# A change to a kernel

A Trainium2 kernel in raw Bass. Each change is traced through the code before it is run; then its result is given, and at the end why.

## The inputs

From the reference program:

~~~python
D_MODEL = 1024
BATCH = 1
SEQ = 1024
DEPTH = 1
EPS = 1e-6
GLA_HEADS = 4
GLA_DK = 48
GLA_DV = 96
GLA_GATE_RANK = 16
GLA_GATE_NORM = 16.0
GLA_CHUNK = 64
DSA_HEADS = 6
DSA_DH = 64
IDX_HEADS = 4
IDX_DIM = 32
TOPK_MAX = 256
QUERY_BLOCK = 128
POOL_GROUPS = 4
POOL_GC = 64
POOL_WINDOWS = (2, 4, 8, 16)
REL_BUCKETS = 32
REL_MAX_DIST = 128
GLA_W = GLA_HEADS * GLA_DV
DSA_W = DSA_HEADS * DSA_DH
POOL_W = POOL_GROUPS * POOL_GC
D_MIX = GLA_W + DSA_W + POOL_W
IN_SIZES = (
    GLA_HEADS * GLA_DK,
    GLA_HEADS * GLA_DK,
    GLA_W,
    GLA_GATE_RANK,
    GLA_W,
    DSA_W,
    DSA_W,
    DSA_W,
    DSA_W,
    IDX_HEADS * IDX_DIM,
    IDX_DIM,
    IDX_HEADS,
    POOL_W,
    POOL_W,
)
IN_COLS = sum(IN_SIZES)
DEPTH_2 = 2
PLE_DIM = 256
N_MIXERS = 2
N_FOX_LAYERS = (DEPTH_2 + 1) // 2
N_DIL_LAYERS = DEPTH_2 // 2
FOX_HEADS = 16
FOX_HEAD_DIM = D_MODEL // FOX_HEADS
FOX_WIDTH = FOX_HEADS * FOX_HEAD_DIM
FOX_IN = 4 * FOX_WIDTH + FOX_HEADS
RMS_EPS = 1e-6
def setup_inputs(seed=0):
    out = dict(first_inputs(seed))
    for name, value in second_inputs(seed + 1).items():
        if name != "x":
            out[name + "_2"] = value
    return out
def setup_inputs(seed=0):
    import zlib
    import numpy as np
    out = dict(_drawn_inputs(seed))
    spreads = {}
    factors = {'gla_gate_b': 4.31,
     'gla_norm_g': 3.595,
     'rel_bias': 8.0,
     'pool_scale': 2.77,
     'fox_norm_2': 8.0,
     'dil_norm_2': 8.0}
    for name, (base, spread) in spreads.items():
        noise = np.random.default_rng([zlib.crc32(name.encode()), seed]).standard_normal(out[name].shape)
        drawn = base * np.exp(spread * noise) if base else spread * noise
        out[name] = __import__('jax').numpy.asarray(drawn.astype(out[name].dtype))
    for name, factor in factors.items():
        out[name] = (out[name] * factor).astype(out[name].dtype)
    return out
~~~

## The kernel

This version passes the check below. Parts that the changes do not touch are left out, as marked.

~~~python
from contextlib import ExitStack
from itertools import product
import math
import numpy as np
import concourse.bass as bass
from concourse import mybir
F32 = mybir.dt.float32
F32R = mybir.dt.float32r
BF16 = mybir.dt.bfloat16
I32 = mybir.dt.int32
ALU = mybir.AluOpType
ACT = mybir.ActivationFunctionType
AX = mybir.AxisListType
P = 128
T = 1024
D = 1024
KB = D // P
NT = T // P
EPS = 1e-6
NEG = -1e30
GH, DK, DV, CH = 4, 48, 96, 64
# ... lines 22 to 25 left out
LARGE = 3e38
IDX_H, IDX_D = 4, 32
DIL_PATTERN = ((128, 1), (512, 4), (2048, 16))
DIL_CLASSES = 4
DIL_ROWS = P // DIL_CLASSES
# ... lines 31 to 33 left out
DIL_WIDTH = 6 * P
def dil_blocks(g, i):
    return min(2, i + 1) if g == 0 else 1 + i // 4
def dil_table(g, i):
    width = dil_blocks(g, i) * P
# ... lines 39 to 83 left out
    for _, _, _, width in steps:
# ... lines 85 to 96 left out
MIXER = dict(dsa=0, fox=1, dil=2)
LAST_ROW = (5, KB - 1, KB - 1)
PAIRS_BEFORE = dict(dsa=0, fox=3, dil=0)
STORES_BEFORE = dict(dsa=0, fox=2, dil=0)
LAST_BEFORE = dict(dsa=0, fox=NT, dil=0)
# ... lines 102 to 105 left out
ORDER = dict(dsa="TTTXT", fox="TTTXT", dil="TTTTTTTTXTXTX")
# ... lines 107 to 111 left out
def proj_units(kind, t):
    halves = 2 * len(ORDER[kind])
# ... lines 114 to 157 left out
PAIR_HALVES = ((0, 0), (0, 1), (1, 0), (1, 1), (2, 0), (2, 1), (3, 0), (4, 0), (3, 1), (4, 1))
def pair_units(kind, p, t):
    def unit(n, part=None):
        return (n // 2, n % 2, part)
    if kind == "fox":
# ... lines 163 to 172 left out
    at, lo, out = head * DV, 0, []
# ... lines 174 to 185 left out
    return p if kind == "dsa" else p % 2
def mask_offset(i):
    return P * (i * (i + 1) // 2)
def host_constants():
    q = np.arange(P)[:, None]
    out = {}
# ... lines 192 to 199 stand in the diff
    for (window, dil), width in zip(DIL_PATTERN, DIL_TABLE):
        x = np.arange(width)[None, :]
        if dil == 1:
            dist = row + P - x
        else:
            dist = DIL_CLASSES * (q % DIL_ROWS + DIL_SPAN - DIL_ROWS - x)
        ok = (dist >= 0) & (dist <= window) & (dist % dil == 0)
        cols.append(np.where(ok, dist, 1e30).astype(np.float32))
    out["c_dist"] = np.concatenate(cols, axis=1)
    out["c_slope"] = np.broadcast_to(-(2.0 ** (-8.0 * np.arange(1, 25) / 24.0)), (P, 24)).astype(np.float32).copy()
    rel = np.maximum(255 - np.arange(384), 0)
    relf = np.maximum(rel, 1).astype(np.float32)
    large = 16 + (np.log(relf / np.float32(16)) / np.float32(math.log(8.0)) * np.float32(16)).astype(np.int32)
    bucket = np.where(rel < 16, rel, np.minimum(large, 31))
    out["c_bucket"] = (np.arange(32)[:, None] == bucket[None, :]).astype(np.float32)
    j = np.arange(P)[:, None]
    i = np.arange(P)[None, :]
    out["c_chunk"] = ((j // CH == i // CH) & (j <= i)).astype(np.int32)
    out["c_keep"] = np.broadcast_to((np.arange(T) % CH != 0), (P, T)).astype(np.float32).copy()
    pool = np.zeros((P, 2, 17), np.float32)
    for g, w in enumerate((2, 4, 8, 16)):
        rows = slice((g % 2) * 64, (g % 2) * 64 + 64)
        pool[rows, g // 2, 0:16] = w / np.minimum(np.arange(16) + 1, w)
        pool[rows, g // 2, 16] = 1.0 / w
    out["c_pool"] = pool
    return out
def build(nc, a):
    ctx = ExitStack()
    with ctx:
        def sb(name, shape, dt=F32):
# ... lines 230 to 232 left out
        def sem(name):
            return ctx.enter_context(nc.semaphore(name))
# ... lines 235 to 244 left out
        diag = sb("diag", [P, P])
# ... lines 246 to 252 left out
        arena = sb("arena", [P, A_COLS])
        proj_all = ps("proj", [P, 1024])
        proj = [proj_all[:, 512 * n:512 * n + 512] for n in range(2)]
        score = ps("score", [P, 2, 1024])
# ... lines 257 to 262 left out
        cd = nc.dram_tensor("decay_scratch", [16, T], F32).ap()
        rd = nc.dram_tensor("bias_scratch", [6, 384], F32).ap()
        class Area:
            def __init__(self, tensor, at=0, end=A_COLS):
                self.t, self.at, self.end = tensor, at, end
            def line(self):
                self.at = -(-self.at // 32) * 32
            def take(self, n):
                r = self.t[:, self.at:self.at + n]
                self.at += n
                assert self.at <= self.end, (self.at, self.end)
                return r
        w_loaded = [sem("w_loaded0"), sem("w_loaded1")]
        w_hi_done = sem("w_hi_done")
        w_split = sem("w_split")
        w_hi_act = sem("w_hi_act")
        w_first = sem("w_first")
        ROW_HALVES = (slice(0, KB // 2), slice(KB // 2, KB))
        HI_BY_ACT = (0, 1, W_FOXF + 1, W_FOXF + 2, W_DIL + 1, W_DIL + 2)
        pass_done = [sem("pass_done0"), sem("pass_done1")]
        pass_free = [sem("pass_free0"), sem("pass_free1")]
        consts, gain_in, ones_in, rest_in = sem("consts"), sem("gain_in"), sem("ones_in"), sem("rest_in")
        eps_set = sem("eps_set")
# ... lines 286 to 289 left out
        def wait_pass(eng, s, p, per, local):
            if p * per + local <= 0:
                return
            eng.wait_ge(s, p * per + local)
# ... lines 294 to 297 left out
        def wview(ap):
            return ap.rearrange("(k p) c -> p k c", p=P)
        w_in = wview(a["w_in"][0])
        w_out = [wview(a["w_out"][0]), wview(a["fox_w_out_2"][0]), wview(a["dil_w_out_2"][0])]
        w_fox = wview(a["fox_w_in_2"][0])
        w_dil = wview(a["dil_w_in_2"][0])
        w_gate = [wview(a["ple_w_gate_2"][m]) for m in range(2)]
# ... lines 305 to 311 stand in the diff
        gv = F.take(3 * T).rearrange("p (t c) -> p t c", c=GH * DV)
        amask = F.take(P).bitcast(I32)
        intra = F.take(2 * P).rearrange("p (n c) -> p n c", n=2)
        kdN = F.take(2 * P).rearrange("p (n c) -> p n c", n=2)
        junk = F.take(DV)
        g_ms = F.take(2 * GH * NT)
        g_last = F.take(2 * 16)
# ... lines 319 to 373 left out
        FX = Area(arena)
        cB = [[FX.take(T) for _ in range(2)] for _ in range(2)]
        crow = FX.take(T)
        ctmp = FX.take(T)
        DL = Area(arena)
# ... lines 379 to 386 left out
        fields = dict(dsa=sparse,
                      fox=pair_area(FX, [crow, ctmp, FX.take(T), FX.take(T)]), dil=attention_area(DL, DIL_WIDTH))
# ... lines 389 to 404 left out
        spare = sets["fox"][1]
        nacc = (spare["q"][0], spare["k"][0])
        nsq = (spare["g"], fields["fox"]["e"])
# ... lines 408 to 420 left out
        def sems(prefix, names):
            return {n: sem(f"{prefix}_{n}") for n in names.split()}
        XIN = [sem(f"x_moved{t}") for t in range(NT)]
# ... lines 424 to 426 left out
        NF = sems("normf", "sq acc sum root r1 q rstd spread scaled hi lo back")
        NF["before"] = {}
        ND = dict(NF, before=dict(sq=4 * KB, acc=4 * (KB - 1), sum=2, root=4, rstd=2, spread=2, scaled=2 * KB, hi=2 * KB, lo=2 * KB))
        FIN = dict(N0, **sems("final", "gain out"))
        def later(eng, events, what, v):
            if v > 0:
                eng.wait_ge(events[what], events["before"].get(what, 0) + v)
        gains12 = sem("gains12")
        IX = sems("idx", "sc relu acc top sel bias biast biasd flip wi diag part first")
        GL = sems("gla", "in win keep last diff mmul lsig cum eb q k kdexp kd kdt kdn a am u su o oe "
                         "ms root rstd on ot gate y ysent pool pmm py z neg")
        PLE = dict(sems("ple", "in tr ev ph pl up t h"), before={})
        PL = [None, PLE, dict(PLE, before=dict(tr=2, ev=2, ph=2, pl=2, up=2 * KB, t=2 * KB, h=2 * KB, **{"in": 16}))]
        PAIR = sems("pair", "gate sdone sread pre mx edone inv rden tdone te pv y ysent yhi ylo bc mix")
        AT = dict(dsa=PAIR, fox=PAIR, dil=sems("dil", "gate sdone sread pre mx edone rden tdone te pv y ysent yhi ylo oev ot"))
        FC = sems("foxc", "x lsig cum sent")
        xsent = sem("xsent")
        xback = sem("xback")
# ... lines 445 to 451 stand in the diff
        def scores_read(eng, kind, p, q):
            S, before = AT[kind], PAIRS_BEFORE[kind]
            chunks = chunks_of(attention_steps(kind))
            starts = chunk_starts(chunks)
            if kind == "dsa":
                wait_pass(eng, S["sread"], before + p, starts[-1], q)
                return
            i = max([0] + [i for i in range(NT) if starts[i + 1] <= q])
            if q == 0 or starts[i + 1] == q:
                eng.wait_ge(S["mx"], 2 * NT * (before + p) + (2 * (i + 1) if q else 0))
            else:
                partial = [q_ for q_ in range(1, q + 1) if q_ not in starts]
                eng.wait_ge(fox_read, p * (starts[-1] - NT) + len(partial))
        block = ctx.enter_context(nc.Block())
        @block.sync
        def _(sp):
            def load(n, src, slot, cols=None):
                wait(sp, w_split, n - 1)
# ... lines 470 to 472 left out
                return sp.dma_start(dst, src)
            def whole(n, src, slot):
                load(n, src, slot).then_inc(w_loaded[slot], 16)
            def col(w, c):
                return w[:, :, c:c + P]
            def small_tables():
                for m in range(1, 5):
                    load_gain(sp, m).then_inc(rest_in, 16)
                sp.wait_ge(GL["z"], 3)
                for half in range(2):
                    sp.dma_start(gw2[96:112, :, 64 * half:64 * half + DK],
                                 a["gla_gate_w2"][0].rearrange("r (g u c) -> u r g c", u=2, c=DK)[half]).then_inc(GL["win"], 16)
                    sp.dma_start(gb[64 * half:64 * half + DK, :],
                                 a["gla_gate_b"][0].rearrange("(g u c) -> u c g", u=2, c=DK)[half],
                                 allow_slow_non_contiguous=True).then_inc(GL["win"], 16)
                for n in range(4):
                    rows = slice(64 * (n % 2), 64 * (n % 2) + 64)
                    sp.dma_start(pw[rows, n // 2, rows], a["pool_w"][0, n]).then_inc(GL["win"], 16)
                sp.dma_start(amask, a["c_chunk"]).then_inc(GL["keep"], 16)
                sp.wait_ge(N0["xs"], NT)
                sp.dma_start(keep, a["c_keep"]).then_inc(GL["keep"], 16)
                sp.dma_start(rb31, a["rel_bias"][31:32, :].broadcast_to([P, 6])).then_inc(GL["in"], 16)
                sp.dma_start(pscale, a["pool_scale"][0].rearrange("(b p) -> p b", p=P), allow_slow_non_contiguous=True).then_inc(GL["in"], 16)
                sp.dma_start(pfix, a["c_pool"]).then_inc(GL["in"], 16)
# ... lines 497 to 500 left out
            for t in (0, 2):
                sp.dma_start(xin[:, t], a["x"][0, t * P:(t + 1) * P, :]).then_inc(XIN[t], 16)
            sp.dma_start(bucket, a["c_bucket"]).then_inc(IX["bias"], 16)
            sp.dma_start(relb, a["rel_bias"]).then_inc(IX["bias"], 16)
            for t in (4, 6):
                sp.dma_start(xin[:, t], a["x"][0, t * P:(t + 1) * P, :]).then_inc(XIN[t], 16)
# ... lines 507 to 511 left out
            sp.dma_start(flip, a["c_flip"]).then_inc(IX["biasd"], 16)
            sp.wait_ge(IX["flip"], 1)
            sp.dma_start(rd, brow).then_inc(IX["biasd"], 16)
# ... lines 515 to 538 left out
            def finished_rows(kind, base):
                m = MIXER[kind]
                for half in range(2):
                    sp.wait_ge(pass_done[half], base + PASSES[kind] * len(ORDER[kind]) - (1 if kind == "dil" else 0))
                sp.wait_ge(AT[kind]["ysent"], 16 * (STORES_BEFORE[kind] + PASSES[kind] - 2))
                for j, k in enumerate(rows_before(m)[:6]):
                    sp.dma_start(act_lo[:, k].bitcast(F32), yd[k * P:(k + 1) * P, :]).then_inc(SPLIT[f"in{j // 2}"], 16)
            def late_row(kind):
                k = rows_before(MIXER[kind])[6]
                sp.wait_ge(AT[kind]["ysent"], 16 * (STORES_BEFORE[kind] + PASSES[kind] - 1))
                sp.dma_start(act_lo[:, k].bitcast(F32), yd[k * P:(k + 1) * P, :]).then_inc(SPLIT["late"], 16)
            def up_and_gate(m):
                for j in range(2):
                    out_block(m, j)
                if m == 1:
                    finished_rows("fox", C_FOX)
                    late_row("fox")
                else:
                    finished_rows("dil", C_DIL)
                    late_row("dil")
                    sp.wait_ge(AT["dil"]["sdone"], 2 * NT * (PASSES["dil"] - 1) + 1)
                    sp.dma_start(hT[:, :, :], xd).then_inc(xback, 16)
                for j in range(2, 4):
                    out_block(m, j)
                for b in range(2):
                    n = W_UP[m] + b
                    wait(sp, w_split, n - 1)
                    dst = w_raw[:, n % 2].rearrange("p k c -> p (k c)").rearrange("p (k c) -> p k c", k=2)
                    sp.dma_start(dst, w_up[m - 1][:, :, b * 512:(b + 1) * 512]).then_inc(w_loaded[n % 2], 16)
                for j in range(4, 8):
                    out_block(m, j)
                for j in range(8):
# ... lines 571 to 578 stand in the diff
                else:
                    if t == 2:
                        sp.wait_ge(GL["ysent"], 16 * 5)
                        finished_rows("dsa", C_DSA)
                    if t == 4:
                        late_row("dsa")
                    sp.wait_ge(N0["raw"], 2 * (t - 2) + 2)
                sp.dma_start(xagain[t % 2], a["x"][0, t * P:(t + 1) * P, :]).then_inc(XIN[t], 16)
# ... lines 587 to 598 left out
            for t in range(NT):
                sp.wait_ge(FIN["out"], t + 1)
                sp.dma_start(a["out"][0, t * P:(t + 1) * P, :], xout[t % 4]).then_inc(XIN[t % 4], 16)
            for n in range(4):
                sp.wait_ge(XIN[n], 16 * 4)
# ... lines 604 to 607 left out
        def landed(n):
            return 16 * sum(pieces[m] for m in range(n % 2, n + 1, 2))
        @block.gpsimd
        def _(pool):
            def split(n, slot, hi, lo, shape):
# ... lines 613 to 622 left out
                else:
                    pool.tensor_tensor(hi, raw, one.unsqueeze(1).broadcast_to([P, KB, P]), ALU.mult).then_inc(w_hi_done, 1)
                    pool.wait_ge(w_hi_done, n + 1 - sum(x < n for x in HI_BY_ACT))
# ... lines 626 to 631 left out
            def sums(i, h):
                w, dst = (i + 1) * P, work[:, i % 2]
                if h > 0:
# ... lines 635 to 638 left out
                    pool.tensor_tensor(dst[:, 0:w], dst[:, 0:w], rel(i, h)[:, 0:w], ALU.add).then_inc(IX["acc"], 1)
                if h == IDX_H - 1:
                    pool.wait_ge(IX["acc"], sums_before(i) + h)
                    pool.tensor_tensor(dst[:, i * P:w], dst[:, i * P:w], diag[:, :], ALU.add).then_inc(IX["diag"], 1)
# ... lines 643 to 658 left out
            def window(dst, src, d, done, rows=slice(0, P)):
                wait(pool, windows, done)
                pool.tensor_copy(dst[rows, 0:d], src[rows, 0:d]).then_inc(windows, 1)
                pool.tensor_tensor(dst[rows, d:T], src[rows, d:T], src[rows, 0:T - d], ALU.add).then_inc(windows, 1)
                if rows.start:
                    pool.wait_ge(windows, done + 2)
            def pooled(b, dst, other, done, n):
                pool.wait_ge(windows, done)
                pool.wait_ge(w_split, n)
                for u, src in enumerate((dst, other)):
                    rows = slice(64 * u, 64 * u + 64)
                    pool.tensor_tensor(src[rows, 0:16], src[rows, 0:16], pfix[rows, b, 0:16], ALU.mult).then_inc(windows, 1)
                pool.wait_ge(windows, done + 2)
                for u, src in enumerate((dst, other)):
                    rows = slice(64 * u, 64 * u + 64)
                    pool.tensor_scalar(dst[rows, :], src[rows, :], pfix[rows, b, 16:17], None, ALU.mult).then_inc(windows, 1)
# ... lines 675 to 722 left out
        def _(pe):
# ... lines 724 to 850 left out
            def gla_step(n):
# ... lines 852 to 864 left out
                for c in range(2):
                    ctok = slice(t * P + c * CH, t * P + (c + 1) * CH)
                    rows = slice(c * CH, (c + 1) * CH)
                    pe.wait_ge(GL["su"], 2 + 4 * n + 2 * c)
                    pe.matmul(obank[rows, 0:192], gq[:, g, ctok], state[:, g], start=True, stop=False,
                              skip_group_check=True)
# ... lines 871 to 964 left out
            def pair_attention(kind, base, first):
                S, R, order, m, before = AT[kind], fields[kind], ORDER[kind], MIXER[kind], PAIRS_BEFORE[kind]
                chunks = chunks_of(attention_steps(kind))
                starts = chunk_starts(chunks)
                C, NB = starts[-1], len(order)
                NW = weight_of(order, NB)
                def project(p, units):
                    for b, half, part in units:
                        n = p * NW + base + weight_of(order, b)
                        c = p * NB + first + b
                        if order[b] == "X":
# ... lines 976 to 983 stand in the diff
                        if i >= NT or c >= len(chunks[i]):
                            return
# ... lines 986 to 1002 stand in the diff
                            return
                        q = starts[i] + c
                        b0, nb = chunks[i][c]
                        for hh in range(2):
                            if c == 0:
                                wait_pass(pe, S["edone"], before + p, 2 * NT, 2 * i + hh + 1)
                            wait_pass(pe, S["te"], before + p, 2 * C, 2 * (q - 1) + hh + 1)
                            for b in range(nb):
                                mm = pe.transpose(score[:, 1, hh * 512 + b * P:hh * 512 + (b + 1) * P],
                                                  R["p"][hh][i % 2][:, (b0 + b) * P:(b0 + b + 1) * P], ident[:, :])
                            mm.then_inc(S["tdone"], 1)
                    def values(i, c):
                        if c >= len(chunks[i]):
                            return
                        q = starts[i] + c
                        b0, nb = chunks[i][c]
                        wait_pass(pe, S["te"], before + p, 2 * C, 2 * q + 2)
                        if c == 0:
                            wait_pass(pe, S["y"], before + p, NT, i - 1)
                        for b in range(nb):
                            for hh in range(2):
                                cols = slice(64 * hh, 64 * hh + 64)
                                mm = pe.matmul(obanks[i % 2][cols, 0:P], Q["v"][0][:, b0 + b, cols],
                                               R["pT"][hh][:, q % 2, b * P:(b + 1) * P],
                                               start=(b0 + b == 0), stop=(b0 + b == i))
                        mm.then_inc(S["pv"], 1)
                    def spread(i, p=p):
                        wait_pass(pe, S["rden"], before + p, NT, i + 1)
# ... lines 1031 to 1044 left out
                    if follow and kind == "fox":
# ... lines 1046 to 1085 left out
                halves = [(b, half, None) for b, half in PAIR_HALVES]
# ... lines 1087 to 1107 left out
            def attention(kind, base, first):
                S, R, order, m = AT[kind], fields[kind], ORDER[kind], MIXER[kind]
                steps = attention_steps(kind)
                chunks = chunks_of(steps)
                starts = chunk_starts(chunks)
                C, N, NB = starts[-1], len(steps), len(order)
# ... lines 1114 to 1124 left out
                def one(p, turn_, follow):
                    Q = sets[kind][turn_]
                    def scores(s, piece):
                        i, hh, segs, _ = steps[s]
                        wait_pass(pe, S["sread"], p, N * pieces, (s - 1) * pieces + piece + 1)
                        for g, buf, c0, j0, nb, _ in segs:
# ... lines 1131 to 1139 left out
                            rows = slice(0, P) if kind == "dil" else slice(64 * hh, 64 * hh + 64)
                            c, end = c0, c0 + nb * P
# ... lines 1142 to 1165 left out
                    def values(s, c):
                        if c >= len(chunks[s]):
                            return
                        i, hh, segs, _ = steps[s]
# ... lines 1170 to 1282 left out
                gate_half(m, KB - 1, 0)
                up_half(m, KB - 1, 0)
            pair_attention("dsa", W_DSA, C_DSA)
            out_passes(0)
            half_T(out_tile(0, 7), C_OUT[0] + 7, out_tile(0, 7) % 2, 1, part=0)
            token_sums(NF, 0, nacc, 4 * (KB - 2) + 2)
            half_T(out_tile(0, 7), C_OUT[0] + 7, out_tile(0, 7) % 2, 1, part=1,
# ... lines 1290 to 1296 stand in the diff
            gate_half(1, KB - 1, 1, part=0)
            token_sums(ND, 0, (dacc,), 2 * (KB - 2) + 1)
            gate_half(1, KB - 1, 1, part=1, inside=lambda: spread_rows(ND, 0, ((0, 36),)))
            up_half(1, KB - 1, 1)
            first_two(ND, W_DIL, C_DIL, {2: lambda: token_sums(ND, 1, (dacc,), 2 * (KB - 1)),
                                         5: lambda: spread_rows(ND, 1, ((0, 44),))})
            attention("dil", W_DIL, C_DIL)
# ... lines 1304 to 1323 left out
        def _(act):
            def evac_half(c, dst, half, scale=1.0, rows=slice(0, P), width=512, banks=proj):
                act.wait_ge(pass_done[half], c + 1)
                act.activation(dst[rows, half * width:(half + 1) * width], banks[half][rows, 0:width],
                               ACT.Copy, scale=scale).then_inc(pass_free[half], 1)
            def evac(c, dst, scale=1.0, width=512):
                for half in range(2):
                    evac_half(c, dst, half, scale=scale, width=width)
# ... lines 1332 to 1337 left out
            act.dma_start(diag[:, :], a["c_diag"]).then_inc(rest_in, 16)
# ... lines 1339 to 1376 left out
            def idx_relu(i, *which):
                w = (i + 1) * P
                for h in which:
# ... lines 1380 to 1386 left out
                    act.activation(rel(i, h)[:, 0:w], score[:, score_half(i, h), 0:w], ACT.Relu, scale=IDX_D ** -0.5).then_inc(IX["relu"], 1)
# ... lines 1388 to 1390 left out
                    if h == 0:
                        act.wait_ge(IX["wi"], 2 if i == 3 else 4)
                        act.wait_ge(IX["sel"], i)
                    ins = act.activation(work[:, i % 2, 0:w] if h == 0 else rel(i, h)[:, 0:w], rel(i, h)[:, 0:w], ACT.Copy,
# ... lines 1395 to 1460 left out
            def load_bias():
                act.wait_ge(GL["ysent"], 16 * 3)
                for h in range(6):
                    base = rd[h:h + 1, 0:256]
                    src = bass.AP(tensor=base.tensor, offset=base.offset, ap=[[1, P], [1, 256]])
# ... lines 1466 to 1500 left out
            def attention(kind, base, rows):
                S, R, order, m, before = AT[kind], fields[kind], ORDER[kind], MIXER[kind], PAIRS_BEFORE[kind]
                steps = attention_steps(kind)
                chunks = chunks_of(steps)
                starts = chunk_starts(chunks)
                C, N, NB = starts[-1], len(steps), len(order)
                scale = 128 ** -0.5 if kind == "dil" else 0.125
                groups = 3 if kind == "dil" else 1
                def decay(p, turn_):
                    if kind == "fox":
                        if p == 0:
                            act.wait_ge(FC["sent"], 16)
                        for hh in range(2):
                            row = cd[2 * p + hh:2 * p + hh + 1, :]
                            act.dma_start(cB[turn_][hh], row.broadcast_to([P, T])).then_inc(decay_in[turn_], 16)
                def projected(p, turn_, units):
                    Q = sets[kind][turn_]
                    roles = DIL_ROLES if kind == "dil" else PAIR_ROLES
                    for b, half, _ in units:
# ... lines 1520 to 1528 left out
                        src = (obanks if not alone and b == (1 if kind == "dil" else 0) else proj)[half][:, :]
                        if role == "q" and kind == "dil":
                            dst = dst[:, half * 512:half * 512 + 512].rearrange("p (i c u) -> p i u c", c=DIL_CLASSES, u=DIL_ROWS)
                            src = src.rearrange("p (i u c) -> p i u c", c=DIL_CLASSES, u=DIL_ROWS)
                        elif role in ("k", "vT") and g > 0:
                            dst = dst.rearrange("p (c u) -> p u c", c=DIL_CLASSES)[:, half * P:(half + 1) * P]
                            src = src.rearrange("p (u c) -> p u c", c=DIL_CLASSES)
# ... lines 1536 to 1543 left out
                def pair(p, turn_, follow):
                    Q = sets[kind][set_of(kind, p)]
                    def exp(i):
                        for hh in range(2):
                            s, width = 2 * i + hh, (i + 1) * P
# ... lines 1549 to 1594 left out
                def one(p, turn_, follow):
                    Q = sets[kind][turn_]
                    def exp(s):
                        width = steps[s][3]
# ... lines 1599 to 1636 left out
                halves = [(b, half, None) for b, half in (PAIR_HALVES if kind != "dil" else product(range(NB), range(2)))]
# ... lines 1638 to 1792 left out
        def _(dve):
# ... lines 1794 to 1853 left out
            def gla_chunk(n, c):
                t, b = n // 2, n % 2
                if c == 0:
                    for u in range(2):
# ... lines 1858 to 1860 left out
                        dve.copy_predicated(intra[:, u], amask, score[:, 1, u * P:(u + 1) * P]).then_inc(g["am"], 1)
                dve.wait_ge(g["u"], 2 * n + c + 1)
                dve.wait_ge(g["su"], 2 + 4 * n + 2 * c)
                for u in range(2):
                    rows, cols = slice(64 * u, 64 * u + DK), slice(u * DV, (u + 1) * DV)
                    dve.scalar_tensor_tensor(state[rows, b, cols], state[rows, b, cols],
                                             dec[rows, b, 2 * t + c:2 * t + c + 1], obanks[1][rows, cols],
                                             ALU.mult, ALU.add).then_inc(g["su"], 1)
# ... lines 1869 to 1896 left out
            sel = 0
            for i in range(2):
                if i:
                    dve.memset(maskb[:, mask_offset(i):mask_offset(i) + P * i], 0.0).then_inc(IX["sel"], 1)
                    sel += 1
                dve.tensor_copy(maskb[:, mask_offset(i) + P * i:mask_offset(i + 1)], diag[:, :]).then_inc(IX["sel"], 1)
# ... lines 1903 to 1907 left out
            for i in range(2, NT):
                w, scores = (i + 1) * P, work[:, i % 2]
                if i == 2:
                    for h in range(IDX_H):
# ... lines 1912 to 1914 left out
                        else:
                            dve.wait_ge(IX["acc"], h)
                            dve.scalar_tensor_tensor(scores[:, 0:w], rel(2, h)[:, 0:w], wi_s[:, i, h:h + 1], scores[:, 0:w],
                                                     ALU.mult, ALU.add).then_inc(IX["acc"], 1)
                    dve.wait_ge(IX["acc"], IDX_H)
                    dve.tensor_tensor(scores[:, i * P:w], scores[:, i * P:w], diag[:, :], ALU.subtract).then_inc(IX["top"], 1)
                    top += 1
                else:
                    dve.wait_ge(IX["diag"], i - 2)
                row = scores[:, 0:w] if i > 2 else scores[:, 0:w][:, ::-1]
                for r in range((TOPK if i > 2 else w - TOPK) // 8):
# ... lines 1926 to 1928 left out
                    dve.match_replace(row, top8, row, -3e38).then_inc(IX["top"], 1)
# ... lines 1930 to 1932 left out
                dve.tensor_scalar(maskb[:, mask_offset(i):mask_offset(i + 1)], scores[:, 0:w], -2e38, NEG,
                                  ALU.is_gt if i > 2 else ALU.is_lt, ALU.mult).then_inc(IX["sel"], 1)
            dve.wait_ge(IX["flip"], 7)
            dve.wait_ge(g["ysent"], 16 * 5)
            def pair_attention(kind):
                S, R, m = AT[kind], fields[kind], MIXER[kind]
                before, stores, ends = PAIRS_BEFORE[kind], STORES_BEFORE[kind], LAST_BEFORE[kind]
                chunks = chunks_of(attention_steps(kind))
                starts = chunk_starts(chunks)
                C = starts[-1]
                def one(p, turn_, follow):
                    Q = sets[kind][set_of(kind, p)]
                    def rows(i, between=None):
                        width = (i + 1) * P
                        wait_pass(dve, S["tdone"], before + p, 2 * C, 2 * starts[i - 1] if i else 2 * (starts[NT - 1] - C))
                        near = width if kind == "fox" else max(width - 2 * P, 0)
                        for c in range(len(chunks[i])):
                            lo = 512 * c
                            w = min(512, width - lo)
                            far = max(0, min(near - lo, w))
                            wait_pass(dve, S["sdone"], before + p, C, starts[i] + c + 1)
                            if c:
                                scores_read(dve, kind, p, starts[i] + c)
                            for hh in range(2):
                                s = 2 * i + hh
# ... lines 1958 to 1966 stand in the diff
                                    continue
                                at = mask_offset(i) + lo
                                if far:
                                    ins = dve.tensor_tensor_reduce(row[:, lo:lo + far], maskb[:, at:at + far], src[:, 0:far], -1.0,
                                                                   most if c else LARGE, ALU.add, ALU.min, most)
                                if far < w:
                                    ins = dve.tensor_tensor(row[:, lo + far:lo + w], src[:, far:w], maskb[:, at + far:at + w], ALU.add)
                                if hh:
                                    ins.then_inc(S["sread"], 1)
                        if kind == "dsa":
                            wait_pass(dve, S["sread"], before + p, C, starts[i + 1])
                            for hh in range(2):
                                s = 2 * i + hh
                                row, most = R["p"][hh][i % 2], R["st"][:, s:s + 1]
                                dve.tensor_tensor_reduce(row[:, near:width], row[:, near:width], tbias[:, 2 * p + hh, 2 * P - width + near:2 * P],
# ... lines 1982 to 1987 stand in the diff
                        dve.reciprocal(inv, R["st"][:, 16 + 2 * i:18 + 2 * i]).then_inc(S["inv"], 1)
                        wait_pass(dve, S["inv"], before + p, NT, i + 1)
                        dve.tensor_copy(R["o"][:, i % 2].rearrange("p (h c) -> p h c", h=2),
                                        inv.unsqueeze(2).broadcast_to([P, 2, 64])).then_inc(S["rden"], 1)
                    def finish(i, p=p, set_=set_of(kind, p), last=False):
                        wait_pass(dve, S["bc"], before + p, NT, i + 1)
# ... lines 1994 to 1998 left out
                        wait_pass(dve, S["mix"], before + p, NT, i + 1)
                        if last:
                            k = LAST_ROW[m]
                            dve.tensor_tensor(act_hi[:, k, tok], obanks[i % 2][:, 0:P], R["o"][:, i % 2], ALU.mult).then_inc(S["yhi"], 1)
                        dve.tensor_tensor(R["y"][:, tok], obanks[i % 2][:, 0:P], R["o"][:, i % 2], ALU.mult).then_inc(S["y"], 1)
                        if last:
                            dve.wait_ge(S["yhi"], ends + i + 1)
                            wait_pass(dve, S["y"], before + p, NT, i + 1)
                            dve.tensor_tensor(act_lo[:, k, tok], R["y"][:, tok], act_hi[:, k, tok].bitcast(F32), ALU.subtract)\
# ... lines 2008 to 2013 stand in the diff
                    for t in range(NT):
                        if t + 1 < NT:
                            rows(t + 1, lambda: reciprocals(t))
                        else:
                            reciprocals(t)
                        if t == 0:
                            wait_pass(dve, S["gate"], before + p, 2, 1)
                            dve.scalar_tensor_tensor(Q["g"], R["e"], 1.0, Q["g"], ALU.add, ALU.mult).then_inc(S["gate"], 1)
                            wait_pass(dve, S["gate"], before + p, 2, 2)
# ... lines 2023 to 2027 left out
            def attention(kind):
                S, R, m = AT[kind], fields[kind], MIXER[kind]
                steps = attention_steps(kind)
                chunks = chunks_of(steps)
                starts = chunk_starts(chunks)
# ... lines 2033 to 2037 left out
                def one(p, turn_, follow):
                    Q = sets[kind][turn_]
                    def sums(s, piece):
                        i, hh, segs, width = steps[s]
                        row = R["p"][s % 2]
                        if piece == 0:
                            wait_pass(dve, S["tdone"], p, C, starts[s - 1] if s else starts[N - 1] - C)
                        for n, (g_, buf, c0, j0, nb, col) in enumerate(segs):
# ... lines 2046 to 2048 left out
                            src = score[:, 0, c0:c0 + nb * P]
                            dst = row[:, col:col + nb * P]
                            lo, hi = dil_table(g_, i)
                            ins = dve.scalar_tensor_tensor(dst, cdist[:, lo:hi], column(cslope, p + 8 * g_),
                                                           src, ALU.mult, ALU.add)
                            ins.then_inc(S["sread"] if n != 0 else S["pre"], 1)
                    def maximum(s):
                        width = steps[s][3]
                        row = R["p"][s % 2]
                        wait_pass(dve, S["sread"], p, N * pieces, (s + 1) * pieces)
                        wait_pass(dve, S["pre"], p, N, s + 1)
                        dve.tensor_reduce(R["st"][:, s:s + 1], row[:, 0:width], AX.X, ALU.max, negate=True)\
                           .then_inc(S["mx"], 1)
                    def output(s):
                        i, hh = steps[s][0:2]
                        wait_pass(dve, S["edone"], p, N, s + 1)
                        dve.reciprocal(R["st"][:, 32 + s:33 + s], R["st"][:, 16 + s:17 + s]).then_inc(S["rden"], 1)
# ... lines 2066 to 2070 left out
                        dve.tensor_scalar(R["o"][:, i % 2, hh * 64:hh * 64 + dh], obanks[s % 2][:, 0:dh],
                                          R["st"][:, 32 + s:33 + s], None, ALU.mult).then_inc(S["oev"], 1)
# ... lines 2073 to 2101 left out
                    for t in range(N):
# ... lines 2103 to 2109 left out
                        if t == 0:
                            wait_pass(dve, S["gate"], p, 2, 1)
                            dve.scalar_tensor_tensor(Q["g"], R["e"], 1.0, Q["g"], ALU.add, ALU.mult).then_inc(S["gate"], 1)
# ... lines 2113 to 2156 left out
                dve.tensor_tensor(act_lo[:, k, tok], tmp[n % 2], act_hi[:, k, tok].bitcast(F32), ALU.subtract).then_inc(N["lo"], 1)
# ... lines 2158 to 2303 left out
~~~

## The check

Each version is built for the chip and then run in the instruction-level simulator with its race detector on. The run must end, and the outputs must be finite and agree with the reference within bounds. A version can fail by a data race, a semaphore race, a deadlock, NaN or inf, wrong values, a read of memory that it has not written, or a refusal by the build. The simulator fills memory that was never written with NaN and refuses most reads of bytes that still belong to an earlier tile.

## Change 1, to the kernel above

~~~diff
--- before.py
+++ after.py
@@ -192,8 +192,6 @@
     out["c_ident"] = np.eye(P, dtype=np.float32)
     out["c_flip"] = np.eye(P, dtype=np.float32)[::-1].copy()
     out["c_ones"] = np.ones((P, P), np.float32)
-    halves = np.concatenate([np.eye(P, dtype=np.float32), np.where(q >= np.arange(P)[None, :], 0.0, NEG).astype(np.float32)], axis=1)
-    out["c_diag_half"] = np.ascontiguousarray(halves.view(np.uint32) >> 16).astype(np.uint16).view(np.int32)
     out["c_diag"] = np.where(q >= np.arange(P)[None, :], 0.0, NEG).astype(np.float32)
     cols = []
     row = DIL_CLASSES * (q % DIL_ROWS) + q // DIL_ROWS
@@ -305,7 +303,6 @@
         w_up = [wview(a["ple_w_up_2"][m]) for m in range(2)]
         NREST = 1 + 4
         h_flat = hT[:, :, :].rearrange("p k t -> p (k t)")
-        diag_half = diag[:, :].bitcast(BF16).rearrange("p (n c) -> p n c", n=2)
         F = Area(h_flat, 0, KB * T)
         gq = F.take(2 * T).rearrange("p (g t) -> p g t", g=2)
         gk = F.take(2 * T).rearrange("p (g t) -> p g t", g=2)
@@ -445,7 +442,7 @@
         windows = sem("pool_windows")
         decay_in = [sem("decay_in0"), sem("decay_in1")]
         dil_in = sem("dil_constants")
-        fox_read, halved = sem("fox_scores_read"), sem("diag_halved")
+        fox_read, fox_near = sem("fox_scores_read"), sem("fox_near_decay")
         def load_gain(eng, m):
             v = (a["norm_g"][0], a["final_norm_g"], a["fox_norm_2"][0], a["dil_norm_2"][0], a["final_norm_2"])[m]
             return eng.dma_start(gains[:, m], v.rearrange("(k p) -> p k", p=P), allow_slow_non_contiguous=True)
@@ -571,8 +568,6 @@
                     whole(W_GATE[m] + j, col(w_gate[m - 1], j * P), (W_GATE[m] + j) % 2)
             for j in range(2):
                 out_block(0, j)
-            sp.wait_ge(IX["sel"], 9)
-            sp.dma_start(diag[:, :].bitcast(I32), a["c_diag_half"]).then_inc(halved, 16)
             for t in range(NT):
                 if t < 2:
                     sp.wait_ge(*((IX["flip"], 7) if t == 0 else (IX["sel"], 9)))
@@ -976,8 +971,6 @@
                             half_X(c, half, R["vT"], 0)
                         else:
                             half_T(n, c, n % 2, half, part)
-                def causal(i, lo, w):
-                    return kind == "fox" and lo + w == (i + 1) * P
                 def one(p, turn_, follow):
                     Q = sets[kind][set_of(kind, p)]
                     def scores(i, c):
@@ -986,17 +979,10 @@
                         scores_read(pe, kind, p, starts[i] + c)
                         lo = 512 * c
                         w = min(512, (i + 1) * P - lo)
-                        masked = causal(i, lo, w)
-                        if masked:
-                            for hh in range(2):
-                                end = hh * 512 + w
-                                pe.matmul(score[:, 0, end - P:end], diag_half[:, 0], diag_half[:, 1], start=True, stop=False,
-                                          skip_group_check=True)
                         for hh in range(2):
                             rows = slice(64 * hh, 64 * hh + 64)
                             mm = pe.matmul(score[:, 0, hh * 512:hh * 512 + w], Q["q"][0][rows, i * P:(i + 1) * P],
-                                           Q["k"][0][rows, lo:lo + w], start=not masked, stop=True,
-                                           skip_group_check=masked)
+                                           Q["k"][0][rows, lo:lo + w], start=True, stop=True)
                         mm.then_inc(S["sdone"], 1)
                     def transposes(i, c):
                         if c >= len(chunks[i]):
@@ -1290,7 +1276,6 @@
                    inside=lambda: spread_rows(NF, 0, ((0, 12), (512, 4))))
             first_two(NF, W_FOXF, C_FOXF, {2: lambda: token_sums(NF, 1, nacc, 4 * (KB - 1)),
                                            KB - 1: lambda: spread_rows(NF, 1, ((0, 28), (512, 20)))})
-            pe.wait_ge(halved, 16)
             pair_attention("fox", W_FOX, C_FOX)
             out_passes(1)
             ple(1)
@@ -1958,9 +1943,16 @@
                                 row, most = R["p"][hh][i % 2], R["st"][:, s:s + 1]
                                 src = score[:, 0, hh * 512:hh * 512 + w]
                                 if kind == "fox":
-                                    ins = dve.tensor_tensor_reduce(row[:, lo:lo + w], cB[turn_][hh][:, lo:lo + w], src, -1.0,
-                                                                   most if c else LARGE, ALU.add, ALU.min, most)
-                                    if c == len(chunks[i]) - 1:
+                                    own = c == len(chunks[i]) - 1
+                                    far = w - P if own else w
+                                    if far:
+                                        ins = dve.tensor_tensor_reduce(row[:, lo:lo + far], cB[turn_][hh][:, lo:lo + far], src[:, 0:far],
+                                                                       -1.0, most if c else LARGE, ALU.add, ALU.min, most)
+                                    if own:
+                                        if hh == 0:
+                                            wait_pass(dve, fox_near, p, 2 * NT, 2 * i + 2)
+                                        ins = dve.tensor_tensor_reduce(row[:, lo + far:lo + w], near_decay(hh), src[:, far:w], -1.0,
+                                                                       most if width > P else LARGE, ALU.add, ALU.min, most)
                                         ins.then_inc(S["mx"], 1)
                                     elif hh:
                                         ins.then_inc(fox_read, 1)
@@ -1982,6 +1974,14 @@
                                                          -1.0, most if near else LARGE, ALU.add, ALU.min, most).then_inc(S["mx"], 1)
                         if between is not None:
                             between()
+                        if kind == "fox" and i + 1 < NT:
+                            wait_pass(dve, S["mx"], before + p, 2 * NT, 2 * i + 2)
+                            near_decays(i + 1)
+                    def near_decay(hh):
+                        return R["p"][hh][0][:, T - P:T]
+                    def near_decays(i):
+                        for hh in range(2):
+                            dve.tensor_tensor(near_decay(hh), cB[turn_][hh][:, i * P:(i + 1) * P], diag[:, :], ALU.add).then_inc(fox_near, 1)
                     def reciprocals(i):
                         wait_pass(dve, S["edone"], before + p, 2 * NT, 2 * i + 2)
                         inv = R["st"][:, 32 + 2 * i:34 + 2 * i]
@@ -2008,6 +2008,9 @@
                                .then_inc(S["ylo"], 1)
                     if kind == "fox":
                         wait_pass(dve, decay_in[turn_], p, 16, 32 - 16 * turn_)
+                        if p > 0:
+                            wait_pass(dve, S["mx"], before + p, 2 * NT, 0)
+                        near_decays(0)
                     rows(0)
                     if p > 0:
                         finish(NT - 1, p - 1, set_of(kind, p - 1))
~~~

### Trace

1. The hunks, in order.
- `host_constants`: `c_diag_half` is dropped; `c_diag` stays.
- Setup: the view `diag_half` is dropped.
- Semaphores: `halved` goes and `fox_near` arrives.
- Sync queue: the wait on `IX["sel"]` 9 and the DMA of `c_diag_half` over `diag` are dropped.
- PE: `causal` and the masking matmuls into `score[:, 0]` are dropped; every score matmul is `start=True, stop=True`.
- PE: `pe.wait_ge(halved, 16)` is dropped.
- DVE `rows`, fox branch: each own chunk is split into a far reduce and a near reduce, with a wait on `fox_near`.
- DVE: `near_decay` is the last 128 columns of `R["p"][hh][0]`, and `near_decays(i)` fills them from `cB` and `diag`.
- DVE pass head: for p > 0 a wait on `S["mx"]`, then `near_decays(0)`.

2. PE hunk. For row i and chunk c the matmul writes `hh*512 .. hh*512+w`, at most 512 fp32 columns, which is one 2 KiB bank. It now starts its own group in that bank. Each bank holds one group, and it is opened by a starting matmul, so `has_written` bits are cleared as the Trainium skill's PSUM page describes. Nothing stays open from the removed mask. `scores_read` still stands ahead of the matmuls. This hunk is closed by `start=True, stop=True`.

3. `diag`. It is filled by `act.dma_start(diag[:, :], a["c_diag"])` and used as fp32 by the indexer. Does anything still overwrite it as packed bf16? The only such write shown was the removed DMA. So `near_decays` sees 0 or -1e30 in fp32, and DVE read the same bytes earlier for `maskb`. The removed `sel` 9 wait had also stood ahead of the reload of `x` at t = 0, which keeps `(IX["flip"], 7)`; t = 1 keeps `sel` 9. Where `xagain` lies is in a left-out line, so no finding rests there.

4. Place of `near_decay`. Fox rows use `R["p"][hh][i % 2]` up to width (i+1)*128. Slot 0 serves i = 0, 2, 4, 6; the widest is 7*128 = 896 columns. `near_decay` takes 896..1023. Row 7 fills 1024 columns but in slot 1. The four rows handed to `pair_area` are `crow`, `ctmp` and two takes, each T wide. For p = 0, are `crow` and `ctmp` still in use? `decay` on ACT waits `FC["sent"]` 16 before loading `cB`, and DVE waits `decay_in`, so the transfer out of `crow` has ended before `near_decays(0)`. Disjoint columns and that chain close the overlap.

5. Counts of `fox_near`. Each `near_decays(i)` adds 2: i = 0 before `rows(0)`, and i+1 after each row with i+1 < 8. That is 16 a pass, matching `2 * NT`. Row 0 of pass 0 waits 2, row 4 waits 10, row 7 waits 16, each already issued. Pass 1 row 0 waits 18, after its own `near_decays(0)`. No deadlock comes from this, since all producers precede on the same queue.

6. Reuse of `near_decay`. After row i, DVE waits `S["mx"]` at `2*i + 2`, and both near reduces of the row carry `then_inc(S["mx"], 1)`. The rewrite for i+1 therefore follows the reads. Across passes, the wait at local 0 demands all 16 counts of each earlier pass, with the three dsa pairs in `before`. This reuse is ordered.

7. Now the running extreme `most = R["st"][:, s:s+1]`. Row 0: width 128, w = 128, far = 0, so only the near reduce runs, with init LARGE. Row 1: width 256, one chunk with c = 0, `own` true, far = 128. For hh = 0 the far reduce starts from LARGE and puts its result in `most`. Then comes `wait_pass(dve, fox_near, p, 2 * NT, 2 * i + 2)`, and then the near reduce with init `most`, since `width > P`, and output `most`.

8. Question: does anything order the far reduce's write of `most` before the near reduce's read? The far instruction has no `then_inc`; `ins` is reassigned by the near one before `ins.then_inc(S["mx"], 1)`. The `fox_near` value 4 was reached by `near_decays(0)` and `near_decays(1)`, both issued before the far reduce, so that wait says nothing about it. For hh = 1 there is not even that wait: far and near are neighbours on the DVE queue.

9. Does program order on one engine suffice? The Trainium skill's Vector engine page says the drain between two Vector operations does not make a same-engine read after a write safe, and that a `[P,1]` statistic used as the next operation's per-partition scalar was read stale without a semaphore. This is that shape: a `[P,1]` accumulator output feeding the next instruction's init, and rewritten by it too.

10. Comparison with neighbouring lines. Between chunks, `if c: scores_read(dve, kind, p, starts[i] + c)` makes DVE wait on its own `fox_read` increment before reading `most`. The dsa near reduce follows a wait on `S["sread"]`. `reciprocal(inv)` is followed by a wait on `S["inv"]`. The far-to-near pair alone has none of these.

11. Middle and last trips. Row 4: width 640, chunk 1 has lo = 512, w = 128, far = 0; its near reduce reads `most` from chunk 0 under the `fox_read` wait, so it is ordered. Row 5: chunk 1 has w = 256, far = 128; the far reduce is ordered after chunk 0, but the near one is not ordered after the far. Row 7: w = 512, far = 384, the same gap. Rows 1, 2, 3, 5, 6, 7 of every fox pass have it, for both heads.

12. Values, were the order kept: the near part adds `cB + mask` to the scores and scales by -1, as the old fused sum did through the bf16 mask; the minimum continues from `most`. Masked entries become about 1e30 and do not win the minimum. So the arithmetic is sound.

13. Weighing. Placement, counts, mask bytes and PSUM groups close. What remains is the read and rewrite of `R["st"][:, s:s+1]` directly after the far reduce writes it, met first at fox pass 0, row 1, head 0, on every schedule. The forecast is that the race detector reports a data race on that statistic before any value is compared.

Verdict before the run: it fails with a data race (chance of passing: 17 in 100).

### Result

The version failed with a data race.

~~~text
RaceCondition: Single-core race (core 0)
READ(arena) without proper synchronization with prior op WRITE(arena) which is DVE instruction #994, but this READ is only synchronized with DVE instructions through #993.
Prior Instruction I-23197 : DVE TENSOR_TENSOR_REDUCE_ADD_MIN wait:S[pair_sdone]>=38 out=[dt.float32@arena_set+5120:[[22000, 128], [1, 128]], dt.float32@arena_set+13570:[[22000, 128], [1, 1]]] in=[dt.float32@arena_set:[[22000, 128], [1, 128]], dt.float32@score_set:[[2048, 128], [1, 128]], 300000000000000000000000000000000000000, -1] isa_opcode=174 verify=True op_name=TENSOR_TENSOR_REDUCE_ADD_MIN rd1_en=True subdim=0 shape=CustomDveShape.TTSS imm2=0.0 row=1 perf_max=0 stateful=False 
Current Instruction I-23199 : DVE TENSOR_TENSOR_REDUCE_ADD_MIN wait:S[fox_near_decay]>=4 out=[dt.float32@arena_set+5248:[[22000, 128], [1, 128]], dt.float32@arena_set+13570:[[22000, 128], [1, 1]]] in=[dt.float32@arena_set+4992:[[22000, 128], [1, 128]], dt.float32@score_set+128:[[2048, 128], [1, 128]], dt.float32@arena_set+13570:[[22000, 128], [1, 1]], -1] isa_opcode=174 verify=True op_name=TENSOR_TENSOR_REDUCE_ADD_MIN rd1_en=True subdim=0 shape=CustomDveShape.TTSS imm2=0.0 row=1 perf_max=0 stateful=False 
~~~

## Trying a fix

Steps 7 to 9 found this. The message's prior instruction #994 is the far reduce of fox pass 0, row 1, head 0. It writes `most` at arena 13570, and the near reduce reads that address, waiting only for `fox_near_decay` 4, which orders it through #993.

~~~diff
--- before.py
+++ after.py
@@ -1949,7 +1949,11 @@
                                         ins = dve.tensor_tensor_reduce(row[:, lo:lo + far], cB[turn_][hh][:, lo:lo + far], src[:, 0:far],
                                                                        -1.0, most if c else LARGE, ALU.add, ALU.min, most)
+                                        if own:
+                                            ins.then_inc(fox_near, 1)
                                     if own:
-                                        if hh == 0:
-                                            wait_pass(dve, fox_near, p, 2 * NT, 2 * i + 2)
+                                        if far or hh == 0:
+                                            split_rows = [sum(j * P % 512 > 0 for j in range(end)) for end in (i, NT)]
+                                            wait_pass(dve, fox_near, p, 2 * NT + 2 * split_rows[1],
+                                                      2 * i + 2 + 2 * split_rows[0] + (hh + 1 if far else 0))
                                         ins = dve.tensor_tensor_reduce(row[:, lo + far:lo + w], near_decay(hh), src[:, far:w], -1.0,
                                                                        most if width > P else LARGE, ALU.add, ALU.min, most)
~~~

Every own far reduce now increments `fox_near`, and its near reduce waits for that count. Rows 1, 2, 3, 5, 6 and 7 add 12 to the 16 of `near_decays`, so a pass makes 28; row 1 waits 5 and 6, row 7 waits 27 and 28. All producers come earlier on the DVE queue. A wrong count would deadlock or race. The remaining risk is a hidden fault in `near_decay`'s columns at a later pass or in the area's next user. Chance of passing: 85 in 100.

The patched version passed the check.

The run confirms the added order and its counts through every fox pass; the patched version was not run on a chip. The patch cures the fault: each far reduce of an own chunk now signals `fox_near`, and its near reduce waits for that signal. It keeps the whole change. The printed lines show no other place to mend.

## Why change 1 failed

The Trainium skill's Vector engine page gives the rule that decides the case: the `DRAIN` after each Vector operation does not make a read after a write on the same engine safe. Here the near reduce needed a wait or an explicit drain after the far one, and the message reports that gap. Before the change one reduce covered each chunk, and `scores_read` ordered one chunk after another. On a chip the skill page's stale `[P,1]` measurement makes harm likely (not run).

The trace in hindsight. The forecast was right. Steps 7 to 9 decided it. The result settles which row and head come first. Step 4 leaned on left-out lines for `pair_area` and for what `FC["sent"]` covers; the message shows the first head's `near_decay` at `arena_set+4992`, inside `crow`. Step 3 left `xagain` open, and the pass of the patched version leaves no fault reported there.

To carry over. When one Vector reduce is split into two that chain through a `[P, 1]` running value, check that the second waits on an increment attached to the first, or to a later instruction of the same queue that completes after it, or that an explicit drain stands between the two; a wait for a count that increments before the first already reach does not order them, even when they come from the same queue.
